# Final layer norm: earlier replicated mean by PSUM accumulation, and centring split between Vector and Pool

A Trainium2 kernel in raw Bass, reviewed for correctness before it was run.

## The reference

~~~python
import jax, jax.numpy as jnp
from jax import lax
import numpy as np
D_MODEL = 1024
BATCH = 1
SEQ = 512
DEPTH = 2
N_MIXERS = 4
HEAD_DIM = 64
N_HEADS = D_MODEL // HEAD_DIM
SWA_KV_HEADS = 4
SWA_WINDOW = 128
SWA_BLOCK = 128
NSA_KV_GROUPS = 2
NSA_CMP_LEN = 32
NSA_CMP_STRIDE = 16
NSA_SEL_LEN = 64
NSA_TOPK = 8
NSA_WINDOW = 512
NSA_QBLOCK = 64
NSA_FORCE_BONUS = 1.0e4
GLA_HEADS = 4
GLA_DK = D_MODEL // 2
GLA_DV = D_MODEL
GLA_GATE_RANK = 16
GLA_TAU = 16.0
GLA_CHUNK = 64
POOL_WINDOWS = (2, 4, 8, 16)
POOL_GROUP = D_MODEL // 4
MEM_LEN = 256
XATTN_HEADS = 4
FFN_DIM = 2816
DN_ALPHA = (2 * DEPTH) ** 0.25
DN_BETA = (8 * DEPTH) ** -0.25
LN_EPS = 1e-5
NEG_INF = -1e30
SWA_IN = N_HEADS * HEAD_DIM + 2 * SWA_KV_HEADS * HEAD_DIM
NSA_IN = N_HEADS * HEAD_DIM + 6 * NSA_KV_GROUPS * HEAD_DIM + 3 * N_HEADS
GLA_IN = 2 * GLA_DK + 2 * GLA_DV + GLA_GATE_RANK
kernel_name = 'hybrid_interleaved_deepnorm_macaron_block'
def layer_norm(x, g, b):
    xf = x.astype(jnp.float32)
    mu = jnp.mean(xf, -1, keepdims=True)
    var = jnp.mean(jnp.square(xf - mu), -1, keepdims=True)
    return ((xf - mu) * lax.rsqrt(var + LN_EPS) * g + b).astype(x.dtype)
def alibi_slopes(n):
    return jnp.exp2(-8.0 * jnp.arange(1, n + 1, dtype=jnp.float32) / n)
def swiglu(x, w_gate, w_up, w_down):
    return (jax.nn.silu(x @ w_gate) * (x @ w_up)) @ w_down
def swa_mixer(x, w_in, sinks, w_out):
    B, S, _ = x.shape
    H, G, d, L = N_HEADS, SWA_KV_HEADS, HEAD_DIM, SWA_BLOCK
    R = H // G
    nb = S // L
    q, k, v = jnp.split(x @ w_in, [H * d, H * d + G * d], axis=-1)
    q = q.reshape(B, nb, L, G, R, d) * d ** -0.5
    k = k.reshape(B, nb, L, G, d)
    v = v.reshape(B, nb, L, G, d)
    prev = lambda t: jnp.concatenate([jnp.zeros_like(t[:, :1]), t[:, :-1]], axis=1)
    kb = jnp.concatenate([prev(k), k], axis=2)
    vb = jnp.concatenate([prev(v), v], axis=2)
    q_abs = jnp.arange(nb)[:, None] * L + jnp.arange(L)[None, :]
    k_abs = jnp.arange(nb)[:, None] * L - L + jnp.arange(2 * L)[None, :]
    dist = q_abs[:, :, None] - k_abs[:, None, :]
    valid = (dist >= 0) & (dist < SWA_WINDOW) & (k_abs[:, None, :] >= 0)
    slopes = alibi_slopes(H).reshape(1, G, R, 1, 1)
    s = jnp.einsum('bnqgrd,bnkgd->bngrqk', q, kb).astype(jnp.float32)
    s = s - slopes * dist[:, None, None].astype(jnp.float32)
    s = jnp.where(valid[:, None, None], s, NEG_INF)
    sink = sinks.astype(jnp.float32).reshape(1, 1, G, R, 1, 1)
    m = jnp.maximum(jnp.max(s, -1, keepdims=True), sink)
    e = jnp.exp(s - m)
    p = e / (jnp.sum(e, -1, keepdims=True) + jnp.exp(sink - m))
    o = jnp.einsum('bngrqk,bnkgd->bnqgrd', p.astype(v.dtype), vb)
    return o.reshape(B, S, H * d) @ w_out
def nsa_mixer(x, w_in, cmp_pos, cmp_w1, cmp_w2, w_out):
    B, S, _ = x.shape
    H, G, d = N_HEADS, NSA_KV_GROUPS, HEAD_DIM
    R = H // G
    L, STR, SL, W, QB = NSA_CMP_LEN, NSA_CMP_STRIDE, NSA_SEL_LEN, NSA_WINDOW, NSA_QBLOCK
    n_cmp = S // STR - 1
    n_sel = S // SL
    topk = min(NSA_TOPK, n_sel)
    f32 = jnp.float32
    splits = [H * d + i * G * d for i in range(7)]
    q, kc, vc, ks, vs, kw, vw, gl = jnp.split(x @ w_in, splits, axis=-1)
    q = q.reshape(B, S, G, R, d) * d ** -0.5
    kv = lambda t: t.reshape(B, S, G, d)
    slopes = alibi_slopes(H).reshape(G, R)
    t_pos = jnp.arange(S)
    def compress(t, pos, w1, w2):
        c = t.reshape(B, S // STR, STR, G, d)
        blocks = jnp.concatenate([c[:, :-1], c[:, 1:]], axis=2) + pos[:, None, :]
        return jax.nn.gelu(jnp.einsum('bnlgd,lde->bnge', blocks, w1)) @ w2
    k_cmp = compress(kv(kc), cmp_pos[0], cmp_w1[0], cmp_w2[0])
    v_cmp = compress(kv(vc), cmp_pos[1], cmp_w1[1], cmp_w2[1])
    blk = jnp.arange(n_cmp) * STR
    dist_c = (t_pos[:, None] - (blk[None, :] + (L - 1) / 2)).astype(f32)
    valid_c = (blk[None, :] + L - 1) <= t_pos[:, None]
    s_c = jnp.einsum('bsgrd,bngd->bgrsn', q, k_cmp).astype(f32) - slopes[:, :, None, None] * dist_c
    p_c = jnp.where(valid_c, jax.nn.softmax(jnp.where(valid_c, s_c, NEG_INF), axis=-1), 0.0)
    o_cmp = jnp.einsum('bgrsn,bngd->bsgrd', p_c.astype(x.dtype), v_cmp)
    sel_start = jnp.arange(n_sel) * SL
    overlap = ((blk[:, None] < sel_start[None, :] + SL) & (blk[:, None] + L > sel_start[None, :])).astype(f32)
    imp = jnp.einsum('bgrsn,nm->bgsm', p_c, overlap)
    cur = t_pos // SL
    j = jnp.arange(n_sel)
    causal_sel = j[None, :] <= cur[:, None]
    forced = (j[None, :] == 0) | (j[None, :] == cur[:, None]) | (j[None, :] == cur[:, None] - 1)
    score = jnp.where(causal_sel, imp + jnp.where(forced, NSA_FORCE_BONUS, 0.0), NEG_INF)
    top_score, sel_idx = lax.top_k(score, topk)
    sel_ok = top_score > 0.5 * NEG_INF
    ks_blocks = kv(ks).reshape(B, n_sel, SL, G, d).transpose(0, 3, 1, 2, 4)
    vs_blocks = kv(vs).reshape(B, n_sel, SL, G, d).transpose(0, 3, 1, 2, 4)
    kw_pad = jnp.pad(kv(kw), ((0, 0), (W, 0), (0, 0), (0, 0)))
    vw_pad = jnp.pad(kv(vw), ((0, 0), (W, 0), (0, 0), (0, 0)))
    b_ix = jnp.arange(B)[:, None, None, None]
    g_ix = jnp.arange(G)[None, :, None, None]
    def query_block(c):
        q0 = c * QB
        qc = lax.dynamic_slice_in_dim(q, q0, QB, axis=1)
        tq = q0 + jnp.arange(QB)
        idx = lax.dynamic_slice_in_dim(sel_idx, q0, QB, axis=2)
        ok = lax.dynamic_slice_in_dim(sel_ok, q0, QB, axis=2)
        k_sel = ks_blocks[b_ix, g_ix, idx]
        v_sel = vs_blocks[b_ix, g_ix, idx]
        kpos = idx[..., None] * SL + jnp.arange(SL)
        dsel = tq[None, None, :, None, None] - kpos
        msel = ok[..., None] & (dsel >= 0)
        s = jnp.einsum('bqgrd,bgqkld->bgrqkl', qc, k_sel).astype(f32)
        s = s - slopes[None, :, :, None, None, None] * dsel[:, :, None].astype(f32)
        s = jnp.where(msel[:, :, None], s, NEG_INF).reshape(B, G, R, QB, topk * SL)
        p = jax.nn.softmax(s, axis=-1).reshape(B, G, R, QB, topk, SL).astype(x.dtype)
        o_sel = jnp.einsum('bgrqkl,bgqkld->bqgrd', p, v_sel)
        kwin = lax.dynamic_slice_in_dim(kw_pad, q0, W + QB, axis=1)
        vwin = lax.dynamic_slice_in_dim(vw_pad, q0, W + QB, axis=1)
        wpos = q0 - W + jnp.arange(W + QB)
        dw = tq[:, None] - wpos[None, :]
        mw = (dw >= 0) & (dw < W) & (wpos[None, :] >= 0)
        sw = jnp.einsum('bqgrd,bkgd->bgrqk', qc, kwin).astype(f32) - slopes[:, :, None, None] * dw.astype(f32)
        pw = jax.nn.softmax(jnp.where(mw, sw, NEG_INF), axis=-1).astype(x.dtype)
        o_win = jnp.einsum('bgrqk,bkgd->bqgrd', pw, vwin)
        return o_sel, o_win
    o_sel, o_win = lax.map(query_block, jnp.arange(S // QB))
    o_sel = jnp.moveaxis(o_sel, 0, 1).reshape(B, S, G, R, d)
    o_win = jnp.moveaxis(o_win, 0, 1).reshape(B, S, G, R, d)
    g = jax.nn.sigmoid(gl.astype(f32)).reshape(B, S, 3, G, R)[..., None]
    o = g[:, :, 0] * o_cmp + g[:, :, 1] * o_sel + g[:, :, 2] * o_win
    return o.astype(x.dtype).reshape(B, S, H * d) @ w_out
def gla_mixer(x, w_in, w_gate2, b_gate, norm_g, w_out):
    B, S, _ = x.shape
    H, C = GLA_HEADS, GLA_CHUNK
    dk, dv = GLA_DK // H, GLA_DV // H
    nc = S // C
    f32 = jnp.float32
    q, k, v, g_lr, r = jnp.split(
        x @ w_in, [GLA_DK, 2 * GLA_DK, 2 * GLA_DK + GLA_DV, 2 * GLA_DK + GLA_DV + GLA_GATE_RANK], axis=-1)
    log_a = jax.nn.log_sigmoid((g_lr @ w_gate2 + b_gate).astype(f32)) / GLA_TAU
    def chunks(t, hd):
        return t.astype(f32).reshape(B, nc, C, H, hd).transpose(1, 0, 3, 2, 4)
    qc = chunks(q, dk) * dk ** -0.5
    kc = chunks(k, dk)
    vc = chunks(v, dv)
    bc = jnp.cumsum(chunks(log_a, dk), axis=3)
    causal = jnp.tril(jnp.ones((C, C), dtype=bool))
    def step(state, inp):
        q_, k_, v_, b_ = inp
        decay = jnp.exp(jnp.where(causal[:, :, None], b_[:, :, :, None, :] - b_[:, :, None, :, :], NEG_INF))
        att = jnp.einsum('bhik,bhjk,bhijk->bhij', q_, k_, decay)
        out = jnp.einsum('bhij,bhjv->bhiv', att, v_) + jnp.einsum('bhik,bhkv->bhiv', q_ * jnp.exp(b_), state)
        b_last = b_[:, :, -1, :]
        state = jnp.exp(b_last)[..., None] * state + jnp.einsum(
            'bhjk,bhjv->bhkv', k_ * jnp.exp(b_last[:, :, None, :] - b_), v_)
        return state, out
    state0 = jnp.zeros((B, H, dk, dv), f32)
    _, o = lax.scan(step, state0, (qc, kc, vc, bc))
    o = o.transpose(1, 0, 3, 2, 4).reshape(B, S, H, dv)
    o = o * lax.rsqrt(jnp.mean(jnp.square(o), -1, keepdims=True) + LN_EPS) * norm_g
    o = o.reshape(B, S, GLA_DV) * jax.nn.silu(r.astype(f32))
    return o.astype(x.dtype) @ w_out
def pool_mixer(x, w_grp, scale):
    B, S, D = x.shape
    ng = len(POOL_WINDOWS)
    xg = x.astype(jnp.float32).reshape(B, S, ng, POOL_GROUP)
    csum = jnp.pad(jnp.cumsum(xg, axis=1), ((0, 0), (1, 0), (0, 0), (0, 0)))
    t = jnp.arange(S)
    pooled = []
    for gi, w in enumerate(POOL_WINDOWS):
        lo = jnp.maximum(t + 1 - w, 0)
        cg = csum[:, :, gi]
        total = cg[:, 1:] - cg[:, lo]
        pooled.append(total / (t + 1 - lo).astype(jnp.float32)[:, None])
    pooled = jnp.stack(pooled, axis=2)
    y = jnp.einsum('bsgc,gce->bsge', pooled - xg, w_grp.astype(jnp.float32)).reshape(B, S, D) * scale
    return y.astype(x.dtype)
def mem_cross_attention(x, mem, w_q, w_kv, w_o):
    B, S, D = x.shape
    M = mem.shape[1]
    Hx = XATTN_HEADS
    dh = D // Hx
    q = (x @ w_q).reshape(B, S, Hx, dh) * dh ** -0.5
    k, v = jnp.split(mem @ w_kv, 2, axis=-1)
    k = k.reshape(B, M, Hx, dh)
    v = v.reshape(B, M, Hx, dh)
    s = jnp.einsum('bshd,bmhd->bhsm', q, k).astype(jnp.float32)
    p = jax.nn.softmax(s, axis=-1).astype(v.dtype)
    o = jnp.einsum('bhsm,bmhd->bshd', p, v).reshape(B, S, D)
    return o @ w_o
def setup_inputs(seed: int = 0) -> dict:
    key = jax.random.key(seed)
    keys = jax.random.split(key, 28)
    D, F, d, H = D_MODEL, FFN_DIM, HEAD_DIM, N_HEADS
    nA, nB, nC, nD = [len(range(k, DEPTH, N_MIXERS)) for k in range(N_MIXERS)]
    L = NSA_CMP_LEN
    def nrm(i, shape, scale):
        return scale * jax.random.normal(keys[i], shape, jnp.float32)
    return {
        'x': nrm(0, (BATCH, SEQ, D), 1.0),
        'mem': nrm(1, (BATCH, MEM_LEN, D), 1.0),
        'ln_g': jnp.ones((DEPTH, 4, D), jnp.float32) + nrm(2, (DEPTH, 4, D), 0.02),
        'ln_b': nrm(3, (DEPTH, 4, D), 0.02),
        'ffn1_w_gate': nrm(4, (DEPTH, D, F), D ** -0.5),
        'ffn1_w_up': nrm(5, (DEPTH, D, F), D ** -0.5),
        'ffn1_w_down': nrm(6, (DEPTH, F, D), DN_BETA * F ** -0.5),
        'ffn2_w_gate': nrm(7, (DEPTH, D, F), D ** -0.5),
        'ffn2_w_up': nrm(8, (DEPTH, D, F), D ** -0.5),
        'ffn2_w_down': nrm(9, (DEPTH, F, D), DN_BETA * F ** -0.5),
        'xattn_w_q': nrm(10, (DEPTH, D, D), D ** -0.5),
        'xattn_w_kv': nrm(11, (DEPTH, D, 2 * D), D ** -0.5),
        'xattn_w_o': nrm(12, (DEPTH, D, D), DN_BETA * D ** -0.5),
        'swa_w_in': nrm(13, (nA, D, SWA_IN), D ** -0.5),
        'swa_sinks': nrm(14, (nA, H), 1.0),
        'swa_w_out': nrm(15, (nA, H * d, D), DN_BETA * D ** -0.5),
        'nsa_w_in': nrm(16, (nB, D, NSA_IN), D ** -0.5),
        'nsa_cmp_pos': nrm(17, (nB, 2, L, d), 0.1),
        'nsa_cmp_w1': nrm(18, (nB, 2, L, d, d), (L * d) ** -0.5),
        'nsa_cmp_w2': nrm(19, (nB, 2, d, d), d ** -0.5),
        'nsa_w_out': nrm(20, (nB, H * d, D), DN_BETA * D ** -0.5),
        'gla_w_in': nrm(21, (nC, D, GLA_IN), D ** -0.5),
        'gla_w_gate2': nrm(22, (nC, GLA_GATE_RANK, GLA_DK), GLA_GATE_RANK ** -0.5),
        'gla_b_gate': nrm(23, (nC, GLA_DK), 0.1),
        'gla_norm_g': jnp.ones((nC, GLA_DV // GLA_HEADS), jnp.float32) + nrm(24, (nC, GLA_DV // GLA_HEADS), 0.02),
        'gla_w_out': nrm(25, (nC, GLA_DV, D), DN_BETA * GLA_DV ** -0.5),
        'pool_w': nrm(26, (nD, len(POOL_WINDOWS), POOL_GROUP, POOL_GROUP), DN_BETA * POOL_GROUP ** -0.5),
        'pool_scale': jnp.ones((nD, D), jnp.float32) + nrm(27, (nD, D), 0.02),
    }
def reference(x, mem, ln_g, ln_b,
              ffn1_w_gate, ffn1_w_up, ffn1_w_down, ffn2_w_gate, ffn2_w_up, ffn2_w_down,
              xattn_w_q, xattn_w_kv, xattn_w_o,
              swa_w_in, swa_sinks, swa_w_out,
              nsa_w_in, nsa_cmp_pos, nsa_cmp_w1, nsa_cmp_w2, nsa_w_out,
              gla_w_in, gla_w_gate2, gla_b_gate, gla_norm_g, gla_w_out,
              pool_w, pool_scale):
    for i in range(DEPTH):
        kind = i % N_MIXERS
        j = i // N_MIXERS
        x = layer_norm(DN_ALPHA * x + 0.5 * swiglu(x, ffn1_w_gate[i], ffn1_w_up[i], ffn1_w_down[i]),
                       ln_g[i, 0], ln_b[i, 0])
        if kind == 0:
            y = swa_mixer(x, swa_w_in[j], swa_sinks[j], swa_w_out[j])
        elif kind == 1:
            y = nsa_mixer(x, nsa_w_in[j], nsa_cmp_pos[j], nsa_cmp_w1[j], nsa_cmp_w2[j], nsa_w_out[j])
        elif kind == 2:
            y = gla_mixer(x, gla_w_in[j], gla_w_gate2[j], gla_b_gate[j], gla_norm_g[j], gla_w_out[j])
        else:
            y = pool_mixer(x, pool_w[j], pool_scale[j])
        x = layer_norm(DN_ALPHA * x + y, ln_g[i, 1], ln_b[i, 1])
        x = layer_norm(DN_ALPHA * x + mem_cross_attention(x, mem, xattn_w_q[i], xattn_w_kv[i], xattn_w_o[i]),
                       ln_g[i, 2], ln_b[i, 2])
        x = layer_norm(DN_ALPHA * x + 0.5 * swiglu(x, ffn2_w_gate[i], ffn2_w_up[i], ffn2_w_down[i]),
                       ln_g[i, 3], ln_b[i, 3])
    return x
_drawn_inputs = setup_inputs
def setup_inputs(seed=0):
    import zlib
    import numpy as np
    out = dict(_drawn_inputs(seed))
    spreads = {}
    factors = {'swa_sinks': 2.918, 'nsa_cmp_pos': 5.17}
    for name, (base, spread) in spreads.items():
        noise = np.random.default_rng([zlib.crc32(name.encode()), seed]).standard_normal(out[name].shape)
        drawn = base * np.exp(spread * noise) if base else spread * noise
        out[name] = __import__('jax').numpy.asarray(drawn.astype(out[name].dtype))
    for name, factor in factors.items():
        out[name] = (out[name] * factor).astype(out[name].dtype)
    return out
~~~

## The kernel before

This version passed the check below.

Parts that the change does not touch are left out, as marked.

~~~python
from contextlib import ExitStack
import numpy as np
import concourse.bass as bass
from concourse import mybir
ALU = mybir.AluOpType
ACT = mybir.ActivationFunctionType
AX = mybir.AxisListType
F32 = mybir.dt.float32
F32R = mybir.dt.float32r
I32 = mybir.dt.int32
P = 128
D = 1024
KC = D // P
SEQ = 512
NT = SEQ // P
MEM = 256
DEPTH = 2
HEADS = 16
FFN = 2816
FPARTS = (8, 7, 7)
NPAIR = sum(FPARTS)
NCMP = SEQ // 16 - 1
EPS = 1e-5
ALPHA = (2 * DEPTH) ** 0.25
MASKED = -1.0e34
SLOTS = 4
RAW = 3
SLAB = KC * P
NLN = 4 * DEPTH
KEEPS = (2, 3, 6)
X_PARTS = (0, 1, 2, 4, 6, 8)
LAST = (4, 5, 6, 7)
FILL = {0: ((0, 0, 1), (0, 1, 1), (0, 2, 2), (0, 4, 2), (0, 6, 1)),
        1: ((0, 7, 1), (0, 8, 2), (0, 10, 2), (0, 12, 2), (0, 14, 2)),
        2: ((1, 0, 1), (1, 1, 1), (1, 2, 1)),
        3: ((1, 3, 1), (1, 4, 1)),
        4: ((1, 5, 1), (1, 6, 1)),
        5: ((1, 8, 2), (1, 10, 2), (1, 12, 2), (1, 14, 2), (1, 7, 1))}
FILL_BEHIND = {1: (1, 4), 5: (3, 6)}
FILL_BANK = (5, 7)
TOKENS = {1: 2, 3: 3}
OUT_BANK = (7, 6, 5)
UP_BANK = (2, 3, 4, 5)
FIRST_BANK = (2, 3, 4)
S_BANK = (4, 5, 6)
T_BANK = {"swa": (2, 3), "nsa": (2, 3, 1), "x": (2, 3)}
O_BANK = {"swa": (0, 1), "nsa": (0,), "x": (0, 1)}
Q_BANK = 7
B_MEAN, B_RSTD, B_SHIFT, B_VAR = 0, 1, 2, 3
def head_pairs(kind):
    if kind == "swa":
        return [(i, i + 4) if e == 0 else (8 + i, 12 + i) for i in range(4) for e in range(2)]
    return [(c, c + 8) for c in range(8)]
def slope(head):
    return float(2.0 ** (-8.0 * (head + 1) / HEADS))
class Stage:
# ... lines 57 to 69 left out
class Mixer:
    BEHIND = 2
# ... lines 72 to 176 left out
def build(nc, io):
# ... lines 178 to 180 left out
    with ExitStack() as ctx:
        def sb(name, shape, dt=F32):
            return ctx.enter_context(nc.sbuf_tensor(name, shape, dt))
        def sem(name):
            return ctx.enter_context(nc.semaphore(name))
        t = sb("t", [P, KC, SEQ])
        x_hi = sb("x_hi", [P, KC, SEQ], F32R)
        x_lo = sb("x_lo", [P, KC, SEQ], F32R)
        h_hi = sb("h_hi", [P, KC, SEQ], F32R)
        h_lo = sb("h_lo", [P, KC, SEQ], F32R)
        w_raw = sb("w_raw", [P, RAW, SLAB])
        w_hi = sb("w_hi", [P, SLOTS, SLAB], F32R)
        w_lo = sb("w_lo", [P, SLOTS, SLAB], F32R)
        memk = sb("memk", [P, 2, KC, MEM], F32R)
        mv = sb("mv", [P, 4096], F32R)
        with nc.sbuf_tensor("ra", [P, 4096], F32R) as ra:
            pass
        rf = sb("rf", [P, 4096])
        with nc.sbuf_tensor("pt", [P, 4, SEQ], F32R) as pt:
            pass
        pf = sb("pf", [P, 4, SEQ])
        f2 = sb("f2", [P, 4096])
        memv = mv[:].rearrange("p (s i d) -> p s i d", s=2, i=2)
        keys = mv[:].rearrange("p (s g k) -> p s g k", s=2, g=4)
        mem_hi = ra[:, 0:2048].rearrange("p (k m) -> p k m", k=KC)
        mem_lo = ra[:, 2048:4096].rearrange("p (k m) -> p k m", k=KC)
        kcmp = ra[:, 3840:3968].rearrange("p (s g n) -> p s g n", s=2, g=2)
        gated = [f2[:, 512 * i:512 * (i + 1)] for i in range(2)]
        hidden = [f2[:, 1024 + 512 * i:1536 + 512 * i] for i in range(2)]
        dsum, qsum = f2[:, 0:512], f2[:, 512:1024]
        square = [f2[:, 1024 + 512 * i:1536 + 512 * i] for i in range(2)]
        mem_raw = f2[:, 2048:4096].rearrange("p (k m) -> p k m", k=KC)
        mean_sb = f2[:, 1024:1536]
        sS = [f2[:, 512 * i:512 * (i + 1)] for i in range(3)]
        pcmp = f2[:, 1536:1792]
        vcmp = f2[:, 1792:2048]
        vals = f2[:, 2048:3072].rearrange("p (b i d) -> p b i d", b=2, i=NT)
        cw1 = f2[:, 2048:4096].rearrange("p (n l e) -> p n l e", n=2, l=8)
        flat = t[:].rearrange("p k s -> p (k s)")
        prob = [a[:, 1280 * i:1280 * (i + 1)] for a in (flat, rf) for i in range(3)]
        scmp = flat[:, 3840:4096]
        stack = [flat[:, 1280 + 1056 * n:1280 + 1056 * (n + 1)] for n in range(2)]
        probx = [flat[:, 1024 * i:1024 * (i + 1)].rearrange("p (i m) -> p i m", i=NT) for i in range(2)]
        lng = sb("lng", [P, NLN, KC])
        lnb = sb("lnb", [P, NLN, KC])
        ones = sb("ones", [P, P])
        ones8 = sb("ones8", [P, P])
        ident = sb("ident", [P, P])
        sinks = sb("sinks", [P, HEADS])
        nsinks = sb("nsinks", [P, HEADS])
        dist = sb("dist", [P, 896])
        eps = sb("eps", [P, 1])
        gates = sb("gates", [P, NT, 48])
        cw2 = sb("cw2", [P, 192])
        cpos = sb("cpos", [P, 64])
# ... lines 236 to 247 left out
        bank = [ctx.enter_context(nc.psum_tensor(f"bank{i}", [P, 512], F32)) for i in range(8)]
# ... lines 249 to 349 left out
        def _(pool):
            at = [0]
            def feed(upto):
                while at[0] <= min(upto, total - 1):
# ... lines 354 to 358 left out
                    pool.tensor_tensor(w_lo[:, slot(s), 0:n * P], w_raw[:, s % RAW, 0:n * P],
                                       w_hi[:, slot(s), 0:n * P].bitcast(F32), ALU.subtract).then_inc(lo_ready, 1)
            pool.memset(ident[:], 0.0).then_inc(pool_set, 1)
            pool.memset(ones[:], 1.0 / D).then_inc(pool_set, 1)
            pool.memset(ones8[:], 8.0 / D).then_inc(pool_set, 1)
            pool.memset(one, 1.0).then_inc(pool_set, 1)
# ... lines 365 to 415 left out
            def memory_split(n):
                pool.wait_ge(mem_hi_ready, n)
                pool.tensor_tensor(mem_lo, mem_raw, mem_hi.bitcast(F32), ALU.subtract).then_inc(mem_lo_ready, 1)
            def mixer(st):
                z, M = st.sem, mixers[st.kind]
# ... lines 421 to 468 left out
            def norm(st):
                first = (st.fill[-1][2] if st.fill else st.out[-1])[-1] + 1
                for j in range(KC):
# ... lines 472 to 478 left out
                    pool.tensor_tensor(x_lo[:, j, :], t[:, j, :], x_hi[:, j, :].bitcast(F32),
                                       ALU.subtract).then_inc(x_ready, 1)
            for st in stages:
                if st.kind == "ffn":
# ... lines 483 to 489 left out
                if st is final:
                    pool.wait_ge(mean_here, 1)
                    for j in LAST:
                        pool.wait_ge(dev, KC * st.ln + j + 1)
                        pool.tensor_tensor(t[:, j, :], t[:, j, :], mean_sb, ALU.subtract).then_inc(cent_pool, 1)
                feed((st.fill[-1][2] if st.fill else st.out[-1])[-1] + SLOTS)
        @block.scalar
        def _(act):
            at = [0]
            def feed(upto):
                while at[0] <= min(upto, total - 1):
                    s, n = at[0], sizes[at[0]]
                    act.wait_ge(raw_landed[s % RAW], 16 * (s // RAW + 1))
                    if s >= SLOTS:
                        act.wait_ge(slab_done, s - SLOTS + 1)
                    act.activation(w_hi[:, slot(s), 0:n * P], w_raw[:, s % RAW, 0:n * P], ACT.Copy).then_inc(hi_ready, 1)
                    at[0] += 1
            for g in (0, 1, 3):
# ... lines 508 to 510 left out
            for k in range(KC):
                act.wait_ge(x_in[(0, 1, 2, 2, 3, 3, 4, 4)[k]], 16)
                act.activation(x_hi[:, k, :], t[:, k, :], ACT.Copy).then_inc(xhi_ready, 1)
                if k == 0:
                    feed(0)
# ... lines 516 to 522 left out
            def memory_round(n):
                act.wait_ge(mem_in, 16 * n)
                act.activation(mem_hi, mem_raw, ACT.Copy).then_inc(mem_hi_ready, 1)
            def ffn(st):
                z = st.sem
# ... lines 528 to 535 left out
                def hi(n, pair):
                    act.wait_ge(z["hidden"], pair + 1)
                    act.activation(h_hi[:, n, :], hidden[pair % 2], ACT.Copy).then_inc(z["hhi"], 1)
                pair = 0
                for part, nf in enumerate(FPARTS):
# ... lines 541 to 554 left out
            def square_chunk(st, j):
                n0 = KC * st.ln
                if j == 2:
                    act.activation(scratch1, eps[:, 0:1], ACT.Sqrt).then_inc(root_ready, 1)
                act.wait_ge(dev, n0 + j + 1)
                if j >= 2:
                    act.wait_ge(qsum_ready, 7 * st.ln + max(j - 2, 1))
                act.activation(square[j % 2], t[:, j, :], ACT.Square).then_inc(sq_ready, 1)
            def norm(st):
                n0 = KC * st.ln
                done = [0]
                def fill(upto):
                    while done[0] < min(upto, len(st.fill)):
                        lay, c, ss = st.fill[done[0]]
                        act.wait_ge(slab_done, ss[-1] + 1)
                        b = bank[FILL_BANK[done[0] % 2]]
                        if c < KC:
                            act.activation(memk[:, 0, c:c + len(ss), :].rearrange("p c m -> p (c m)"),
                                           b[:, 0:MEM * len(ss)], ACT.Copy).then_inc(fill_hi, 1)
                        else:
                            f = P * (c - KC)
                            act.activation(memv[:, 0, :, f:f + 256], b[:].rearrange("p (i d) -> p i d", i=2),
                                           ACT.Copy).then_inc(fill_hi, 1)
                        done[0] += 1
                def ahead(m):
                    if m < len(st.fill):
                        feed(st.fill[m][2][-1] + SLOTS)
                feed(st.out[-1][-1] + SLOTS)
                act.wait_ge(mean_tok, st.ln + 1)
                act.activation(msq4, bank[B_SHIFT][:, 0:4], ACT.Square).then_inc(msq_ready, 1)
                act.wait_ge(stat, 2 * st.ln + 1)
                act.activation(std4, var4, ACT.Sqrt, bias=eps[:, 0:1]).then_inc(std_ready, 1)
                if st is final:
                    act.wait_ge(cent, n0 + 1)
                    act.activation(mean_sb, bank[B_MEAN][:], ACT.Copy).then_inc(mean_here, 1)
                fill(1)
                ahead(0)
                for j in range(KC):
                    act.wait_ge(scaled, n0 + j + 1)
                    b = lnb[:, st.ln, j:j + 1]
                    if st is final:
                        act.activation(t[:, j, :], t[:, j, :], ACT.Identity, bias=b).then_inc(out_ready, 1)
                    else:
                        act.activation(x_hi[:, j, :], t[:, j, :], ACT.Identity, bias=b).then_inc(xhi_ready, 1)
                    if st.keeps:
                        act.activation(t[:, j, :], t[:, j, :], ACT.Identity, bias=b).then_inc(x_full, 1)
                    if j == 0 and st.ln not in FILL_BEHIND:
                        ahead(1)
                    after = FILL_BEHIND.get(st.ln, (1, 3, 5))
                    if j in after:
                        m = after.index(j) + 1
                        ahead(m)
                        fill(m + 1)
                for m in range(len(st.fill)):
                    fill(m + 1)
                    ahead(m)
            def out_squares(st, load=None):
                for j in range(KC):
                    feed(st.out[0][j] + 3)
# ... lines 614 to 616 left out
            def turned(st, M, n):
                z = st.sem
                for tn in M.turns:
                    if tn.at == n and M.on_act(tn.m):
                        w = M.turn_width(tn)
                        act.wait_ge(z["t"], tn.m + 1)
                        if tn.m >= 4:
                            act.wait_ge(z["pv"], M.value_of(tn.m - 4) + 1)
                        act.activation(pf[:, tn.m % 4, 0:w], bank[M.t_bank(tn.m)][:, 0:w], ACT.Copy).then_inc(z["ta"], 1)
            def q_round(st, M, p, b):
                z = st.sem
# ... lines 628 to 632 left out
            def keys_round(st, g, b):
                r = slice(64 * (g % 2), 64 * (g % 2) + 64)
                for copy in range(2):
                    act.activation(keys[64 * copy:64 * copy + 64, 0, g, :], b[r, :], ACT.Copy).then_inc(st.sem["khi"], 1)
            def mixer(st):
                z, M = st.sem, mixers[st.kind]
                sl = st.slab
                if st.kind == "swa":
# ... lines 641 to 649 left out
                    act.activation(vals[:, :, 0:2, :].rearrange("p b i d -> p i b d"),
                                   bank[5][:].rearrange("p (i b d) -> p i b d", i=2, b=2), ACT.Copy).then_inc(z["vhi"], 1)
                    feed(sl["q2"] + 1)
                else:
                    feed(sl["q0"] - 1)
                    for n, name in enumerate(("kc", "vc")):
                        act.wait_ge(slab_done, sl[name] + 1)
                        for g in range(2):
                            act.activation(stack[n][0:64, 512 * g:512 * g + 512],
                                           bank[FIRST_BANK[n]][64 * g:64 * g + 64, :], ACT.Copy).then_inc(z["stk2"], 1)
                        feed(sl[("q0", "vs")[n]])
                    for n, name in enumerate(("ks", "kw")):
# ... lines 662 to 669 left out
                    for n in range(2):
                        act.wait_ge(z["c1"], n + 1)
                        act.activation(bsb[n][0:64, :], bank[(3, 5)[n]][64:128, 0:66], ACT.Copy).then_inc(z["bsb"], 1)
                    for n in range(2):
                        act.wait_ge(z["hsum"], n + 1)
# ... lines 675 to 677 left out
                    act.activation(kcmp[:, 0, :, 0:NCMP],
                                   bank[4][:, 0:64].rearrange("p (g n) -> p g n", g=2)[:, :, 0:NCMP],
                                   ACT.Copy).then_inc(z["chi"], 1)
                    act.wait_ge(z["c2"], 2)
                    for b in range(2):
                        for g in range(2):
                            r = slice(32 * g, 32 * g + 32)
                            act.activation(vcmp[64 * b + 32 * g:64 * b + 32 * g + 32, P * b + 64 * g:P * b + 64 * g + 64],
                                           bank[6][r, 0:64], ACT.Copy).then_inc(z["chi"], 1)
                    values_nsa(st, 0)
                    feed(sl["q1"])
                    values_nsa(st, 1)
                act.wait_ge(dist_ready, 4)
                for n in range(M.end):
# ... lines 692 to 705 left out
                    for p in range(8):
                        v = M.last_value(p)
                        if M.after[v] + 1 == n:
                            act.wait_ge(z["pv"], v + 1)
                            act.activation(h_hi[:, p, :], bank[M.o_bank(p)][:], ACT.Copy).then_inc(z["ohi"], 1)
                memory_in()
                out_squares(st, 2 if st.kind == "swa" else 3)
            def values_nsa(st, k):
# ... lines 714 to 720 left out
                act.activation(vals[:, :, i, :], src[:, 0:256].rearrange("p (b d) -> p b d", b=2),
                               ACT.Copy).then_inc(z["vhi"], 1)
                act.activation(gates[:, i, :], src[:, 256:304], ACT.Exp, scale=-1.0).then_inc(z["gexp"], 1)
            def exponentials(st, M, u):
                z = st.sem
                act.wait_ge(z["add"], u.n + 1)
                if u.br == "cmp":
                    if u.p:
# ... lines 729 to 742 left out
            def cross(st):
                z, sl = st.sem, st.slab
                def q_copy(c):
# ... lines 746 to 748 left out
                    act.wait_ge(slab_done, sl[f"q{c}"] + 1)
                    act.activation(h_hi[:, 4 + 2 * (h % 2) + f, :], b[:], ACT.Copy, scale=1 / 16).then_inc(z["qhi"], 1)
                def turned(h, j):
                    act.wait_ge(z["t"], 2 * h + j + 1)
                    if h:
                        act.wait_ge(z["pv"], 2 * h)
                    act.activation(pt[:, j, :], bank[T_BANK["x"][j]][:], ACT.Copy).then_inc(z["hi"], 1)
                for c in range(4):
                    q_copy(c)
                for h in range(4):
# ... lines 759 to 776 left out
                    for f in range(2):
                        act.wait_ge(z["pv"], 2 * h + f + 1)
                        act.activation(h_hi[:, 2 * h + f, :], bank[O_BANK["x"][f]][:], ACT.Copy).then_inc(z["ohi"], 1)
                out_squares(st)
            for st in stages:
# ... lines 782 to 788 left out
                if st.ln == 1:
                    act.dma_start(cpos[:], io["cmp_pos"]).then_inc(cmp_in, 16)
                    act.wait_ge(mem_lo_ready, 2)
                    act.dma_start(f2[:, 2048:4096], io["cmp_w1"]).then_inc(cmp_in, 16)
        @block.vector
        def _(dve):
            dve.wait_ge(iota_done, 3)
            dve.tensor_copy(dist[:, 0:512], dist_i[:, 0:512]).then_inc(dist_f, 1)
            dve.tensor_scalar(dist[:, 512:640], dist_i[:, 512:640], 15.5, None, ALU.add).then_inc(dist_f, 1)
            dve.tensor_copy(dist[:, 640:896], dist_i[:, 640:896]).then_inc(dist_f, 1)
            def remainder(s):
                dve.wait_ge(hi_ready, s + 1)
                dve.tensor_tensor(w_lo[:, slot(s), :], w_raw[:, s % RAW, :], w_hi[:, slot(s), :].bitcast(F32),
                                  ALU.subtract).then_inc(lo_dve, 1)
            for k in range(KC):
                dve.wait_ge(xhi_ready, k + 1)
                dve.tensor_tensor(x_lo[:, k, :], t[:, k, :], x_hi[:, k, :].bitcast(F32),
                                  ALU.subtract).then_inc(x_ready, 1)
                if k == 0:
                    remainder(0)
            def out_chunk(st, part, j):
# ... lines 810 to 818 left out
                if not last:
                    dve.wait_ge(slab_done, st.out[part][j] + 1)
                    if part == 0:
                        dve.scalar_tensor_tensor(out=tj, in0=tj, scalar=ALPHA, in1=b[:], op0=ALU.mult,
                                                 op1=ALU.add).then_inc(out_free, 1)
                    else:
                        dve.wait_ge(out_free, out_reads(st, part - 1, j))
                        dve.tensor_tensor(tj, tj, b[:], ALU.add).then_inc(out_free, 1)
                    return
                if part:
                    dve.wait_ge(out_free, out_reads(st, part - 1, j))
                if j == 0:
                    dve.wait_ge(slab_done, st.out[part][0] + 1)
                    if part == 0:
                        dve.scalar_tensor_tensor(out=tj, in0=tj, scalar=ALPHA, in1=b[:], op0=ALU.mult,
                                                 op1=ALU.add).then_inc(out_free, 1)
                    else:
                        dve.tensor_tensor(tj, tj, b[:], ALU.add).then_inc(out_free, 1)
                    dve.wait_ge(shift_ready, st.ln + 1)
                    dve.tensor_tensor(tj, tj, bank[B_SHIFT][:], ALU.subtract).then_inc(dev, 1)
                    return
                if part == 0:
                    dve.scalar_tensor_tensor(out=tj, in0=tj, scalar=ALPHA, in1=bank[B_SHIFT][:], op0=ALU.mult,
                                             op1=ALU.subtract).then_inc(upre, 1)
                else:
                    dve.tensor_tensor(tj, tj, bank[B_SHIFT][:], ALU.subtract).then_inc(upre, 1)
                if j > 1:
                    square_sum(st, j - 1)
                dve.wait_ge(slab_done, st.out[part][j] + 1)
                dve.wait_ge(upre, 7 * st.ln + j)
                dve.tensor_tensor(tj, tj, b[:], ALU.add).then_inc(dev, 1)
                dve.wait_ge(dev, n0 + j + 1)
                sofar = bank[B_MEAN][:]
                if j == 1:
                    dve.tensor_tensor(sofar, t[:, 0, :], tj, ALU.add).then_inc(dsum_ready, 1)
                else:
                    dve.wait_ge(dsum_ready, 7 * st.ln + j - 1)
                    dve.tensor_tensor(sofar if j < KC - 1 else dsum, sofar, tj, ALU.add).then_inc(dsum_ready, 1)
            def square_sum(st, j):
                dve.wait_ge(sq_ready, KC * st.ln + j + 1)
                sofar = bank[B_RSTD][:]
                if j == 1:
                    dve.tensor_tensor(sofar, square[0], square[1], ALU.add).then_inc(qsum_ready, 1)
                else:
                    dve.wait_ge(qsum_ready, 7 * st.ln + j - 1)
                    dve.tensor_tensor(sofar if j < KC - 1 else qsum, sofar, square[j % 2], ALU.add).then_inc(qsum_ready, 1)
            def norm(st):
                n0 = KC * st.ln
                square_sum(st, KC - 1)
                dve.wait_ge(sq_tok, st.ln + 1)
                dve.wait_ge(msq_ready, st.ln + 1)
                dve.tensor_tensor(var4, bank[B_VAR][:, 0:4], msq4, ALU.subtract).then_inc(stat, 1)
                dve.wait_ge(std_ready, st.ln + 1)
                dve.reciprocal(rstd4, std4).then_inc(stat, 1)
                def centre(j):
                    dve.tensor_tensor(t[:, j, :], t[:, j, :], bank[B_MEAN][:], ALU.subtract).then_inc(cent, 1)
                def scale(j):
                    if st is final and j in LAST:
                        dve.wait_ge(cent_pool, LAST.index(j) + 1)
                    else:
                        dve.wait_ge(cent, n0 + j + 1)
                    dve.scalar_tensor_tensor(out=t[:, j, :], in0=t[:, j, :], scalar=lng[:, st.ln, j:j + 1],
                                             in1=bank[B_RSTD][:], op0=ALU.mult, op1=ALU.mult).then_inc(scaled, 1)
                def lo(j):
                    dve.wait_ge(xhi_ready, KC * (st.ln + 1) + j + 1)
                    dve.wait_ge(scaled, n0 + j + 1)
                    dve.scalar_tensor_tensor(out=x_lo[:, j, :], in0=t[:, j, :], scalar=lnb[:, st.ln, j:j + 1],
                                             in1=x_hi[:, j, :].bitcast(F32), op0=ALU.add,
                                             op1=ALU.subtract).then_inc(x_ready, 1)
                done = [0]
                def fill(upto):
                    while done[0] < min(upto, len(st.fill)):
                        lay, c, ss = st.fill[done[0]]
                        dve.wait_ge(fill_hi, st.fill0 + done[0] + 1)
                        b = bank[FILL_BANK[done[0] % 2]]
                        if c < KC:
                            dst = memk[:, :, c:c + len(ss), :].rearrange("p s c m -> p s (c m)")
                            dve.tensor_tensor(dst[:, 1, :], b[:, 0:MEM * len(ss)], dst[:, 0, :].bitcast(F32),
                                              ALU.subtract).then_inc(fill_lo, 1)
                        else:
                            f = P * (c - KC)
                            dve.tensor_tensor(memv[:, 1, :, f:f + 256], b[:].rearrange("p (i d) -> p i d", i=2),
                                              memv[:, 0, :, f:f + 256].bitcast(F32), ALU.subtract).then_inc(fill_lo, 1)
                        done[0] += 1
                if st.ln == 0:
                    dve.wait_ge(consts_in, 64)
                dve.wait_ge(mean_rep, st.ln + 1)
                centre(0)
                fill(1)
                dve.wait_ge(rstd_rep, st.ln + 1)
                for j in range(KC):
                    scale(j)
                    if j and st is not final and not st.keeps:
                        lo(j - 1)
                    if j == 0 and st is final:
                        dve.wait_ge(mean_here, 1)
                    if j + 1 < KC and not (st is final and j + 1 in LAST):
                        centre(j + 1)
                    after = FILL_BEHIND.get(st.ln, (1, 3, 5))
                    if j - 1 in after:
                        fill(after.index(j - 1) + 2)
                if st is not final and not st.keeps:
                    lo(KC - 1)
                fill(len(st.fill))
            def ffn(st):
                z = st.sem
                def hid(part, n, pair):
                    dve.wait_ge(z["gated"], pair + 1)
                    dve.wait_ge(slab_done, st.up[part][n][1] + 1)
                    if pair >= 2:
                        dve.wait_ge(z["hhi"], pair - 1)
                        dve.wait_ge(z["hlo"], pair - 1)
                    dve.scalar_tensor_tensor(out=hidden[pair % 2], in0=gated[pair % 2], scalar=0.5,
                                             in1=bank[UP_BANK[(2 * pair + 1) % 4]][:], op0=ALU.mult,
                                             op1=ALU.mult).then_inc(z["hidden"], 1)
                def lo(n, pair):
                    dve.wait_ge(z["hhi"], pair + 1)
                    dve.tensor_tensor(h_lo[:, n, :], hidden[pair % 2], h_hi[:, n, :].bitcast(F32),
                                      ALU.subtract).then_inc(z["hlo"], 1)
                pair = 0
                for part, nf in enumerate(FPARTS):
# ... lines 940 to 947 left out
            def q_rest(st, M, p, b):
                z = st.sem
                for half in range(2):
# ... lines 951 to 953 left out
                    dve.scalar_tensor_tensor(out=dst[other, 6 + p % 2, :], in0=b[r, :],
                                             scalar=0.125 / slope(M.pairs[p][half]),
                                             in1=dst[r, 6 + p % 2, :].bitcast(F32), op0=ALU.mult,
                                             op1=ALU.subtract).then_inc(z["qlo"], 1)
            def keys_rest(st, g, b):
                r = slice(64 * (g % 2), 64 * (g % 2) + 64)
                dve.wait_ge(st.sem["khi"], 2 * g + 2)
                for copy in range(2):
                    dve.tensor_tensor(keys[64 * copy:64 * copy + 64, 1, g, :], b[r, :],
                                      keys[r, 0, g, :].bitcast(F32), ALU.subtract).then_inc(st.sem["klo"], 1)
            def mixer(st):
                z, M = st.sem, mixers[st.kind]
# ... lines 966 to 977 left out
                else:
# ... lines 979 to 986 left out
                    for n in range(2):
# ... lines 988 to 995 left out
                        dve.scalar_tensor_tensor(out=hv, in0=av, scalar=cst[0:64, n:n + 1], in1=bv, op0=ALU.add,
                                                 op1=ALU.add).then_inc(z["hsum"], 1)
                    dve.wait_ge(z["chi"], 1)
                    dve.tensor_tensor(kcmp[:, 1, :, 0:NCMP],
                                      bank[4][:, 0:64].rearrange("p (g n) -> p g n", g=2)[:, :, 0:NCMP],
                                      kcmp[:, 0, :, 0:NCMP].bitcast(F32), ALU.subtract).then_inc(z["clo"], 1)
                def gate(k):
                    g = gates[:, NT - 1 - k, :]
# ... lines 1004 to 1030 left out
                def biased(u):
                    dve.wait_ge(z["s"], u.n + 1)
                    src = bank[S_BANK[u.n % 3]]
                    if u.br == "cmp":
# ... lines 1035 to 1045 left out
                        dve.tensor_tensor(s3, s3, m8[:, :, None].to_broadcast([P, 8, 32]),
                                          ALU.subtract).then_inc(z["add"], 1)
                        return
                    ring = 2 if st.kind == "swa" else 3
# ... lines 1050 to 1064 left out
                    dve.tensor_tensor_reduce(dst, src[:, 0:w], bias, -slope(h), first, ALU.add, ALU.min,
                                             negm[:, c:c + 1]).then_inc(z["add"], 1)
                for n in range(M.end):
                    if n < M.n:
# ... lines 1069 to 1090 left out
            def cross(st):
# ... lines 1092 to 1101 left out
                for h in range(4):
# ... lines 1103 to 1112 left out
                    for j in range(2):
                        dve.wait_ge(z["hi"], 2 * h + j + 1)
                        dve.tensor_tensor(pt[:, 2 + j, :], bank[T_BANK["x"][j]][:], pt[:, j, :].bitcast(F32),
                                          ALU.subtract).then_inc(z["lo"], 1)
                    if h < 2:
                        q_rest_x(2 * h + 5)
                    for f in range(2):
                        dve.wait_ge(z["ohi"], 2 * h + f + 1)
                        dve.tensor_tensor(h_lo[:, 2 * h + f, :], bank[O_BANK["x"][f]][:],
                                          h_hi[:, 2 * h + f, :].bitcast(F32), ALU.subtract).then_inc(z["olo"], 1)
                for j in range(KC):
                    out_chunk(st, 0, j)
# ... lines 1125 to 1133 left out
        def _(pe):
# ... lines 1135 to 1146 left out
            def together(st, group):
# ... lines 1148 to 1166 left out
                for s, dst in group:
# ... lines 1168 to 1170 left out
                    pe.matmul(dst, w_hi[:, slot(s), (KC - 1) * P:KC * P], x_lo[:, KC - 1, :], start=False,
                              stop=True).then_inc(slab_done, 1)
            def alone(st, s, dst):
                pe.wait_ge(hi_ready, s + 1)
# ... lines 1175 to 1225 left out
            def out_slab(st, part, j, chunks):
# ... lines 1227 to 1230 left out
                for k in chunks:
                    if k == 0 and j >= 3:
# ... lines 1233 to 1236 left out
                        else:
                            pe.wait_ge(dev, KC * st.ln + j - 2)
                    if k == 0 and j < 3 and part:
                        pe.wait_ge(out_free, out_reads(st, part - 1, (6, 7, 5)[j]))
# ... lines 1241 to 1243 left out
            def fill_slabs(st, m, chunks=range(KC)):
# ... lines 1245 to 1247 left out
                    pe.wait_ge(fill_lo, st.fill0 + m - 1)
                elif m == 0:
                    pe.wait_ge(mem_lo_ready, 1 if st.ln == 0 else 3 if st.ln == 5 else 2)
                    pe.wait_ge(dev, KC * st.ln + 6)
                elif chunks[0] == 0:
                    pe.wait_ge(dev, KC * st.ln + 7)
                if c < KC:
                    for n, s in enumerate(ss):
                        for k in chunks:
                            chunk(s, b[:, MEM * n:MEM * (n + 1)], mem_hi, mem_lo, k, KC)
                    return
                for s in ss:
                    wait_lo(pe, s)
                for i in range(2):
                    if 4 * i in chunks:
                        last = token_major(ss, b[:, 256 * i:256 * i + 256], i, mem_hi, mem_lo, 256)
                if KC - 1 in chunks:
                    last.then_inc(slab_done, 2)
            def warm(n):
                for _ in range(n):
                    pe.matmul(bank[4][:, 0:P], ones[:], ones[:], start=True, stop=True)
            def norm(st):
                if st.fill:
                    fill_slabs(st, 0)
                if not st.fill:
                    warm(6)
                pe.wait_ge(dsum_ready, 7 * st.ln + 7)
                for i in range(NT):
                    last = pe.matmul(bank[B_SHIFT][:, i:i + 1], dsum[:, P * i:P * i + P], ones[:, 0:1], start=True,
                                     stop=True)
                last.then_inc(mean_tok, 1)
                pe.wait_ge(qsum_ready, 7 * st.ln + 7)
                for i in range(NT):
                    last = pe.matmul(bank[B_VAR][:, i:i + 1], qsum[:, P * i:P * i + P], ones[:, 0:1], start=True,
                                     stop=True)
                last.then_inc(sq_tok, 1)
                pe.matmul(bank[B_MEAN][:], ones[:], dsum, start=True, stop=True).then_inc(mean_rep, 1)
                if len(st.fill) > 1:
                    fill_slabs(st, 1, range(0, 2))
                pe.wait_ge(stat, 2 * st.ln + 2)
                for i in range(NT):
                    last = pe.transpose(bank[B_RSTD][:, P * i:P * i + P], rstd4[:, i:i + 1].to_broadcast([P, P]), ident[:])
                last.then_inc(rstd_rep, 1)
                if not st.fill and st is not final:
                    warm(8)
                if len(st.fill) > 1:
                    fill_slabs(st, 1, range(2, KC))
                for m in range(2, len(st.fill)):
                    fill_slabs(st, m)
            def shift(st):
                pe.wait_ge(pool_set, 6)
                pe.wait_ge(out_free, out_reads(st, len(st.out) - 1, 0))
                pe.matmul(bank[B_SHIFT][:], ones8[:], t[:, 0, :], start=True, stop=True).then_inc(shift_ready, 1)
            def out(st, part, begun):
                n = FPARTS[part] if st.kind == "ffn" else KC
                for j in range(KC):
                    out_slab(st, part, j, range(begun.get(j, 0), n))
                    if j == 1 and part == len(st.out) - 1:
                        shift(st)
            def ffn(st):
                z = st.sem
# ... lines 1309 to 1343 left out
            def scores(st, M, u):
                z = st.sem
                if u.n >= 3:
                    pe.wait_ge(z["add"], u.n - 2)
                elif u.n and st.kind == "swa":
                    pe.wait_ge(z[("vhi", "vlo")[u.n - 1]], 1)
# ... lines 1350 to 1365 left out
                pe.matmul(dst[:, 0:u.width], q, keys[:, 0, g, ks], start=True, stop=False)
                pe.matmul(dst[:, 0:u.width], q, keys[:, 1, g, ks], start=False, stop=True).then_inc(z["s"], 1)
            def copied(st, M, m):
                pe.wait_ge(st.sem["ta" if M.on_act(m) else "td"], M.copies(m))
# ... lines 1370 to 1654 left out
def kernel(**inputs):
# ... lines 1656 to 1659 left out
    io = {k: nc.dram_tensor(k + "_dram", v.shape, mybir.dt.from_np(v.dtype), kind="ExternalInput").ap()
          for k, v in arrays.items()}
    io["out"] = nc.dram_tensor("out_dram", (P, KC, SEQ), F32, kind="ExternalOutput").ap()
# ... lines 1663 to 1666 left out
~~~

## The change

The last layer norm has no slab work to hide its latency, so the change starts its mean sooner. TensorE multiplies `ones` by the sum of the first seven chunks and then accumulates the eighth chunk `t[:, KC - 1, :]` into the same bank, so the replicated mean need not wait for the last Vector addition. ScalarE copies that mean to SBUF at once. Vector then centres chunks 0 to 2 in the gaps of the variance chain while Pool centres chunks 3 to 7. The full sum for the per-token mean goes to a new buffer, `dtotal`.

~~~diff
--- before.py
+++ after.py
@@ -28,9 +28,9 @@
 SLAB = KC * P
 NLN = 4 * DEPTH
 KEEPS = (2, 3, 6)
 X_PARTS = (0, 1, 2, 4, 6, 8)
-LAST = (4, 5, 6, 7)
+LAST = (3, 4, 5, 6, 7)
 FILL = {0: ((0, 0, 1), (0, 1, 1), (0, 2, 2), (0, 4, 2), (0, 6, 1)),
         1: ((0, 7, 1), (0, 8, 2), (0, 10, 2), (0, 12, 2), (0, 14, 2)),
         2: ((1, 0, 1), (1, 1, 1), (1, 2, 1)),
         3: ((1, 3, 1), (1, 4, 1)),
@@ -207,8 +207,9 @@
         kcmp = ra[:, 3840:3968].rearrange("p (s g n) -> p s g n", s=2, g=2)
         gated = [f2[:, 512 * i:512 * (i + 1)] for i in range(2)]
         hidden = [f2[:, 1024 + 512 * i:1536 + 512 * i] for i in range(2)]
         dsum, qsum = f2[:, 0:512], f2[:, 512:1024]
+        dtotal = f2[:, 2048:2560]
         square = [f2[:, 1024 + 512 * i:1536 + 512 * i] for i in range(2)]
         mem_raw = f2[:, 2048:4096].rearrange("p (k m) -> p k m", k=KC)
         mean_sb = f2[:, 1024:1536]
         sS = [f2[:, 512 * i:512 * (i + 1)] for i in range(3)]
@@ -579,15 +580,15 @@
                 def ahead(m):
                     if m < len(st.fill):
                         feed(st.fill[m][2][-1] + SLOTS)
                 feed(st.out[-1][-1] + SLOTS)
+                if st is final:
+                    act.wait_ge(mean_rep, st.ln + 1)
+                    act.activation(mean_sb, bank[B_MEAN][:], ACT.Copy).then_inc(mean_here, 1)
                 act.wait_ge(mean_tok, st.ln + 1)
                 act.activation(msq4, bank[B_SHIFT][:, 0:4], ACT.Square).then_inc(msq_ready, 1)
                 act.wait_ge(stat, 2 * st.ln + 1)
                 act.activation(std4, var4, ACT.Sqrt, bias=eps[:, 0:1]).then_inc(std_ready, 1)
-                if st is final:
-                    act.wait_ge(cent, n0 + 1)
-                    act.activation(mean_sb, bank[B_MEAN][:], ACT.Copy).then_inc(mean_here, 1)
                 fill(1)
                 ahead(0)
                 for j in range(KC):
                     act.wait_ge(scaled, n0 + j + 1)
@@ -852,9 +853,13 @@
                 if j == 1:
                     dve.tensor_tensor(sofar, t[:, 0, :], tj, ALU.add).then_inc(dsum_ready, 1)
                 else:
                     dve.wait_ge(dsum_ready, 7 * st.ln + j - 1)
-                    dve.tensor_tensor(sofar if j < KC - 1 else dsum, sofar, tj, ALU.add).then_inc(dsum_ready, 1)
+                    if st is final:
+                        dve.tensor_tensor((dtotal, dsum, sofar)[min(KC - 1 - j, 2)], dsum if j == KC - 1 else sofar, tj,
+                                          ALU.add).then_inc(dsum_ready, 1)
+                    else:
+                        dve.tensor_tensor(sofar if j < KC - 1 else dsum, sofar, tj, ALU.add).then_inc(dsum_ready, 1)
             def square_sum(st, j):
                 dve.wait_ge(sq_ready, KC * st.ln + j + 1)
                 sofar = bank[B_RSTD][:]
                 if j == 1:
@@ -863,16 +868,21 @@
                     dve.wait_ge(qsum_ready, 7 * st.ln + j - 1)
                     dve.tensor_tensor(sofar if j < KC - 1 else qsum, sofar, square[j % 2], ALU.add).then_inc(qsum_ready, 1)
             def norm(st):
                 n0 = KC * st.ln
+                def centre(j):
+                    dve.tensor_tensor(t[:, j, :], t[:, j, :], bank[B_MEAN][:], ALU.subtract).then_inc(cent, 1)
                 square_sum(st, KC - 1)
+                if st is final:
+                    dve.wait_ge(mean_here, 1)
+                    centre(0)
                 dve.wait_ge(sq_tok, st.ln + 1)
                 dve.wait_ge(msq_ready, st.ln + 1)
                 dve.tensor_tensor(var4, bank[B_VAR][:, 0:4], msq4, ALU.subtract).then_inc(stat, 1)
+                if st is final:
+                    centre(1)
                 dve.wait_ge(std_ready, st.ln + 1)
                 dve.reciprocal(rstd4, std4).then_inc(stat, 1)
-                def centre(j):
-                    dve.tensor_tensor(t[:, j, :], t[:, j, :], bank[B_MEAN][:], ALU.subtract).then_inc(cent, 1)
                 def scale(j):
                     if st is final and j in LAST:
                         dve.wait_ge(cent_pool, LAST.index(j) + 1)
                     else:
@@ -902,18 +912,16 @@
                         done[0] += 1
                 if st.ln == 0:
                     dve.wait_ge(consts_in, 64)
                 dve.wait_ge(mean_rep, st.ln + 1)
-                centre(0)
+                centre(2 if st is final else 0)
                 fill(1)
                 dve.wait_ge(rstd_rep, st.ln + 1)
                 for j in range(KC):
                     scale(j)
                     if j and st is not final and not st.keeps:
                         lo(j - 1)
-                    if j == 0 and st is final:
-                        dve.wait_ge(mean_here, 1)
-                    if j + 1 < KC and not (st is final and j + 1 in LAST):
+                    if j + 1 < KC and st is not final:
                         centre(j + 1)
                     after = FILL_BEHIND.get(st.ln, (1, 3, 5))
                     if j - 1 in after:
                         fill(after.index(j - 1) + 2)
@@ -1268,21 +1276,29 @@
                     pe.matmul(bank[4][:, 0:P], ones[:], ones[:], start=True, stop=True)
             def norm(st):
                 if st.fill:
                     fill_slabs(st, 0)
-                if not st.fill:
+                total = dsum
+                if st is final:
+                    total = dtotal
+                    pe.wait_ge(dsum_ready, 7 * st.ln + 6)
+                    pe.matmul(bank[B_MEAN][:], ones[:], dsum, start=True, stop=False)
+                    pe.wait_ge(dev, KC * (st.ln + 1))
+                    pe.matmul(bank[B_MEAN][:], ones[:], t[:, KC - 1, :], start=False, stop=True).then_inc(mean_rep, 1)
+                elif not st.fill:
                     warm(6)
                 pe.wait_ge(dsum_ready, 7 * st.ln + 7)
                 for i in range(NT):
-                    last = pe.matmul(bank[B_SHIFT][:, i:i + 1], dsum[:, P * i:P * i + P], ones[:, 0:1], start=True,
+                    last = pe.matmul(bank[B_SHIFT][:, i:i + 1], total[:, P * i:P * i + P], ones[:, 0:1], start=True,
                                      stop=True)
                 last.then_inc(mean_tok, 1)
                 pe.wait_ge(qsum_ready, 7 * st.ln + 7)
                 for i in range(NT):
                     last = pe.matmul(bank[B_VAR][:, i:i + 1], qsum[:, P * i:P * i + P], ones[:, 0:1], start=True,
                                      stop=True)
                 last.then_inc(sq_tok, 1)
-                pe.matmul(bank[B_MEAN][:], ones[:], dsum, start=True, stop=True).then_inc(mean_rep, 1)
+                if st is not final:
+                    pe.matmul(bank[B_MEAN][:], ones[:], dsum, start=True, stop=True).then_inc(mean_rep, 1)
                 if len(st.fill) > 1:
                     fill_slabs(st, 1, range(0, 2))
                 pe.wait_ge(stat, 2 * st.ln + 2)
                 for i in range(NT):
~~~

## The check

The check is the build for the chip, then a run in the instruction-level simulator with its race detector on. The run must end, and the outputs must be finite and agree with the reference within bounds. The ways it can end:

A. it passes
B. a data race: two accesses to the same memory (SBUF, PSUM or DRAM) that nothing orders, a PSUM bank conflict among them
C. a semaphore race: a wait that different increments can meet, or an increment or clear that is not ordered with a wait and can change what the wait sees
D. deadlock or hang: instructions wait on each other for ever, whether the build finds the cycle, the simulator stops, or the run times out
E. NaN or inf turns up in an output or on the way
F. wrong values: finite, but they differ from the reference by more than the check allows
G. a read of memory that was never written or still holds another tile's data, or an access out of bounds
H. the build refuses the kernel: no space, an operand or instruction that the hardware rules do not allow, or a check of the builder such as low-precision accumulation
I. the chip stops the program with an error

## The review, before the run

The final stage has `st.ln` = 7 and n0 = 56.

**Counts**
- `dsum_ready` still rises seven times, to 56. Step j=6 writes `dsum` (count 55) and j=7 writes `dtotal` (count 56). PE's waits for 55 and 56 match these.
- `mean_rep` rises once, to 8. The old matmul is guarded by `if st is not final`.
- `cent` reaches 59 from centres 0, 1 and 2, and `scale(2)` waits for 59. `cent_pool` reaches 5, matching the five entries of `LAST`.
- No cycle is visible. PE needs `dev` 64, ACT needs `mean_rep`, DVE needs `mean_here`, and `square_sum(7)` needs only ACT's squares, which come earlier.

**PSUM**
- In bank 0, the j=6 step is the last reader of the partial sum, and PE waits for it (55). PE's pair with `start=True` then `start=False` has nothing between it in that bank.
- ACT reads bank 0 after `mean_rep`. DVE reads it only after `mean_here`, so the two readers do not collide.
- Bank 2 (shift) is last read by the j=7 `upre` step. DVE waits on that before `dev` 64, so the token matmuls behind `dsum_ready` 56 are safe.

**SBUF aliases**
- `dtotal` is `f2[:, 2048:2560]`. The last visible users are the third memory round and its split, ordered through `mem_lo_ready` 3 at norm 5. It is fully written before it is read.
- `dsum` over `gated[0]` is now written one chunk earlier. The gated reads already lie behind the `slab_done` of the out slabs.
- `mean_sb` is the same bytes as `square[0]`. `square_sum(6)` reads it before the `dev` 64 instruction, so the order rests on DVE program order up to `dev` 64, for which ACT itself waits in `square_chunk(st, 7)` before the copy. No semaphore waits on `qsum_ready` 55 here. This is thinner than before but holds if the engine completes in order.

**The chunks Pool rewrites**

Pool runs `pool.wait_ge(mean_here, 1)`, waits for `dev`, and subtracts in place from `t[:, j, :]`. Before the change, `mean_here` followed `cent` 57. That in turn came after DVE's wait on `sq_tok`, so after every `dsum_ready` and `qsum_ready` step had finished. Now the chain is `dev` 64 → PE matmul on `t[:, 7, :]` → `mean_rep` → ACT copy → `mean_here` → Pool.

- Chunks 3 to 6: their DVE sum reads are covered by PE's wait for 55. ACT's squares precede the copy in ACT order.
- Chunk 7: PE's own read precedes `mean_rep`. DVE's read in `dtotal = dsum + tj` is different. It is issued after the `dev` 64 instruction and signals `dsum_ready` 56.
- PE waits for 56 only after it has incremented `mean_rep`. ACT waits for `mean_tok` only after it has incremented `mean_here`. Pool waits for neither.

So DVE's read of `t[:, 7, :]` and Pool's write `t[:, 7, :] -= mean_sb` have no ordering path. Pool's `pool.wait_ge(dev, KC * st.ln + j + 1)` at j=7 is 64, which is exactly the increment just before the unordered read.

In time, the read would probably finish long before. Pool first has a PE pair, an ACT copy and four subtractions to get through. The values would therefore likely be right, but a detector that follows semaphores has no edge here. A wait by Pool on `dsum_ready` 56 before j=7 would close it.

**Numerics and shapes**

All operands are fp32, and the chunks, the sums and the replicated mean are `[128, 512]`. The mean is the same sum split in two, scaled by `ones` = 1/D. The variance still uses a consistent total.

The place that deserves the least trust is Pool's chunk 7 against the `dtotal` addition. The `mean_sb` overwrite of `square[0]` comes second.

A 15%, B 77%, C 2%, D 2%, E 0.5%, F 2%, G 0.5%, H 0.5%, I 0.5%

Forecast: B

## The result

The version failed with a data race.

~~~text
RaceCondition: Single-core race (core 0)
WRITE(t) without proper synchronization with prior op READ(t) which is DVE instruction #1485, but this WRITE is only synchronized with DVE instructions through #1484.
Prior Instruction I-8539 : DVE TensorTensor wait:S[dsum_ready]>=55 out=[dt.float32@f2_set+2048:[[4096, 128], [1, 512]]] in=[dt.float32@f2_set:[[4096, 128], [1, 512]], dt.float32@t_set+3584:[[4096, 128], [1, 512]]] op=AluOpType.add  update:S[dsum_ready]++1
Current Instruction I-2170 :  PL TensorTensor wait:S[dev]>=64 out=[dt.float32@t_set+3584:[[4096, 128], [1, 512]]] in=[dt.float32@t_set+3584:[[4096, 128], [1, 512]], dt.float32@f2_set+1024:[[4096, 128], [1, 512]]] op=AluOpType.subtract  update:S[cent_pool]++1
~~~

## The repair

A later version passed the same check. Against the failing version:

~~~diff
--- before.py
+++ after.py
@@ -484,20 +484,20 @@
                     ffn(st)
                 elif st.kind == "x":
                     cross(st)
                 else:
                     mixer(st)
                 if st.keeps:
                     norm(st)
                 if st is final:
                     pool.wait_ge(mean_here, 1)
+                    pool.wait_ge(dsum_ready, 7 * (st.ln + 1))
                     for j in LAST:
-                        pool.wait_ge(dev, KC * st.ln + j + 1)
                         pool.tensor_tensor(t[:, j, :], t[:, j, :], mean_sb, ALU.subtract).then_inc(cent_pool, 1)
                 feed((st.fill[-1][2] if st.fill else st.out[-1])[-1] + SLOTS)
         @block.scalar
         def _(act):
             at = [0]
             def feed(upto):
                 while at[0] <= min(upto, total - 1):
                     s, n = at[0], sizes[at[0]]
                     act.wait_ge(raw_landed[s % RAW], 16 * (s // RAW + 1))
~~~

## Why

The fault is a missing order between Vector's last addition into the running sum and Pool's in-place centring of chunk 7. The final stage has `st.ln` = 7.

For j = 7, Vector finishes the chunk with `dve.tensor_tensor(tj, tj, b[:], ALU.add).then_inc(dev, 1)`, which brings `dev` to 64. It then waits for `dev` 64 and for `dsum_ready` at 7·7 + 7 − 1 = 55. After that it issues the changed addition, which reads `dsum` and `t[:, 7, :]`, writes `dtotal` and brings `dsum_ready` to 56.

Pool's path to the same chunk no longer passes through that addition:
- TensorE waits for `dsum_ready` 55 and `dev` 64, multiplies by `t[:, KC - 1, :]` and raises `mean_rep`.
- ScalarE waits for `mean_rep`, copies the mean and raises `mean_here`.
- Pool waits for `mean_here` and, at j = 7, for `dev` at 8·7 + 7 + 1 = 64. It then subtracts in place.

Every Vector event on this path is at or before the `dev` 64 addition. TensorE waits for `dsum_ready` 56 only after it has issued the matmul that raises `mean_rep`.

The message matches. The prior instruction waits for `dsum_ready` 55 and writes `f2_set+2048`, which is `dtotal`. It reads `t_set+3584`, and 3584 / 512 = 7. The current Pool instruction waits for `dev` 64 and writes the same chunk. Pool is ordered with Vector through #1484, and the read is #1485, the very next one.

Before the change, ScalarE raised `mean_here` only after `act.wait_ge(cent, n0 + 1)`. `centre(0)` came behind `mean_rep`, whose matmul TensorE issued after its wait for `dsum_ready` 56. That chain ordered the last sum read before Pool's write. Two steps together removed it: the mean now starts from `dsum` and `t[:, KC - 1, :]`, and `mean_here` now follows `mean_rep` directly instead of `cent`.

Chunks 3 to 6 are not affected. Their sum reads are counted in `dsum_ready` 55, for which TensorE waits before it starts the mean. So adding 3 to `LAST` is not the cause.

The repair adds `pool.wait_ge(dsum_ready, 7 * (st.ln + 1))`, which is 56. The increment belongs to the reading instruction, so the wait puts Pool's write after the read has completed. This cures the fault rather than hiding it. The repaired version passed.

The removal of `pool.wait_ge(dev, KC * st.ln + j + 1)` takes no part in the cure. That wait has become redundant: Vector's last addition itself waits for `dev` 64, so `dsum_ready` 56 implies every `dev` count the loop asked for. The new wait cannot close a cycle: Vector's addition for j = 7 directly follows the `dev` 64 addition and waits only for `dev` 64 and `dsum_ready` 55, both of which already lie behind the `mean_here` for which Pool has waited.

The wait stands before the whole loop, although only chunk 7 needs it. A version that waits just before j = 7 would close the same gap (not run). The evidence does not show the actual times of the read and the write, nor what the early start of the mean gains.

## On a chip

The hazard is real in kind, because the Trainium skill's architecture overview says that engines run independently and that unsynchronised access to the same memory is a true hazard. If Pool wrote first, `dtotal` would hold a centred chunk 7 and the variance would come out wrong, with nothing in the kernel to report it. By the code this is unlikely: before that write come a matmul, a ScalarE copy and four Pool subtractions, against one Vector addition; no run on a chip is shown.

## The review in hindsight

The forecast was right, and for the right pair of accesses. The deciding step was to follow chunk 7 separately from chunks 3 to 6, and to notice that `dev` 64 "is exactly the increment just before the unordered read". The tool's #1484 and #1485 say the same. Comparing the old chain to `mean_here` with the new one showed which edge had vanished.

The proposed wait on `dsum_ready` 56 is the one the repair added, though the repair places it ahead of the whole loop.

The second suspicion, the overwrite of `square[0]` by `mean_sb`, was rightly left as thin but held. The repair does not touch that order, and the repaired version passed.

## What to carry to other kernels

When a change lets a result start earlier from partial data, list every semaphore edge the old, later result carried to other engines, and check which in-place writers relied on it. A wait on the producer's increment ("chunk ready") does not cover readers of that chunk that come later on the producing engine; the writer needs a path from the completion of every such reader, on each engine that reads, for example through that reader's own increment. Check the last trip by itself, since earlier trips may still be covered by a count that stops one short.
